# A change to a kernel

A Trainium2 kernel in raw Bass. Each change is traced through the code before it is run; then its result is given, and at the end why.

## The inputs

From the reference program:

~~~python
D_MODEL = 2048
BATCH = 1
SEQ = 256
DEPTH = 1
DEC_BATCH = 8
DEC_SEQ = 1
PAST_LEN = 2048
PAGE_SIZE = 128
D_MIX = D_MODEL
D_S5 = D_MIX // 2
D_M2 = D_MIX - D_S5
S5_CH = 16
S5_GROUPS = D_S5 // S5_CH
S5_N = 64
M2_HEADDIM = 64
M2_HEADS = D_M2 // M2_HEADDIM
M2_NGROUPS = 2
M2_DSTATE = 128
M2_CONV = 4
M2_CHUNK = 128
M2_CONV_DIM = D_M2 + 2 * M2_NGROUPS * M2_DSTATE
D_IN_PROJ = D_S5 + D_M2 + M2_CONV_DIM + M2_HEADS
MEM_LEN = 256
XA_HEADS = 4
XA_HEADDIM = D_MODEL // XA_HEADS
MOE_GROUPS = 4
MOE_PER_GROUP = 8
MOE_EXPERTS = MOE_GROUPS * MOE_PER_GROUP
MOE_TOPK = 2
MOE_FF = D_MODEL // 8
RMS_EPS = 1e-6
kernel_name = 'hymba_s5_ssd_hmoe_decode_step'
~~~

The reference program's inputs, by name, type and shape:

~~~text
x_prompt: float32 [1, 256, 2048]
x_sample: float32 [8, 1, 2048]
mem_prompt: float32 [1, 256, 2048]
state_s5_re: float32 [1, 8, 64, 64]
state_s5_im: float32 [1, 8, 64, 64]
state_ssm: float32 [1, 8, 16, 64, 128]
state_conv: float32 [1, 8, 3, 1536]
cache_mem_k: float32 [1, 8, 256, 4, 512]
cache_mem_v: float32 [1, 8, 256, 4, 512]
norm_mix_w: float32 [1, 2048]
w_in: float32 [1, 2048, 3600]
s5_a_re: float32 [1, 64, 64]
s5_a_im: float32 [1, 64, 64]
s5_log_dt: float32 [1, 64]
s5_b_re: float32 [1, 64, 64, 16]
s5_b_im: float32 [1, 64, 64, 16]
s5_c_re: float32 [1, 64, 16, 64]
s5_c_im: float32 [1, 64, 16, 64]
s5_d: float32 [1, 1024]
s5_glu_w: float32 [1, 1024, 1024]
s5_glu_b: float32 [1, 1024]
s5_norm_w: float32 [1, 1024]
m2_conv_w: float32 [1, 4, 1536]
m2_conv_b: float32 [1, 1536]
m2_dt_bias: float32 [1, 16]
m2_a_log: float32 [1, 16]
m2_d: float32 [1, 16]
m2_norm_w: float32 [1, 1024]
w_out: float32 [1, 2048, 2048]
norm_xa_w: float32 [1, 2048]
norm_mem_w: float32 [1, 2048]
xa_wq: float32 [1, 2048, 2048]
xa_wk: float32 [1, 2048, 2048]
xa_wv: float32 [1, 2048, 2048]
xa_wo: float32 [1, 2048, 2048]
norm_ffn_w: float32 [1, 2048]
router_coarse_w: float32 [1, 2048, 4]
router_coarse_b: float32 [1, 4]
router_fine_w: float32 [1, 2048, 32]
router_fine_b: float32 [1, 32]
moe_w_gate: float32 [1, 32, 2048, 256]
moe_w_up: float32 [1, 32, 2048, 256]
moe_w_down: float32 [1, 32, 256, 2048]
norm_final_w: float32 [2048]
~~~

## The kernel

This version passes the check below. Parts that the changes do not touch are left out, as marked.

~~~python
from contextlib import ExitStack
import math
import concourse.bass as bass
from concourse import mybir
F32, I32, BF16 = mybir.dt.float32, mybir.dt.int32, mybir.dt.bfloat16
ALU = mybir.AluOpType
ACT = mybir.ActivationFunctionType
AX = mybir.AxisListType
P = 128
D = 2048
KB = D // P
TP, TS = 256, 8
# ... lines 13 to 50 left out
    def __init__(self, sem, n=0):
        self.sem, self.base, self.n = sem, n, n
# ... lines 53 to 61 left out
    def at(self, count):
        return self.base + count
# ... lines 64 to 67 left out
def build(nc, I, O):
    Signal.every, Signal.spare = [], []
    ctx = ExitStack()
    with ctx, nc.allow_non_contiguous_dma(reason="small parameters, loaded once"):
# ... lines 72 to 82 left out
        S, H = SH[:, 0:6144], SH[:, 6144:6144 + 28 * T]
        M = sb("M", [P, 8192 + KB * T])
# ... lines 85 to 192 left out
        def put_unit(sp, pair, j):
            e = pair * 2 + j % 2
            if j < 4:
                half = j // 2
                for w, name in enumerate(("moe_w_gate", "moe_w_up")):
# ... lines 198 to 328 left out
        with nc.Block() as block:
            @block.sync
            def _(sp):
# ... lines 332 to 344 left out
                for i, name in enumerate(("state_s5_re", "state_s5_im")):
                    load(h0rows[:, i], I[name][0].rearrange("(a b) (t g) n -> (b t) a (g n)", a=2, g=2), s5_in)
                for i, name in enumerate(("s5_b_re", "s5_b_im")):
                    load(braw[:, i], I[name][0].rearrange("(t a) n c -> (a n) t c", a=2), s5_in)
                load_through(sp, 3)
                for i, name in enumerate(("s5_c_re", "s5_c_im")):
# ... lines 351 to 420 left out
            def _(pe):
# ... lines 422 to 448 left out
                def s5_rows():
# ... lines 450 to 455 left out
                    for i, r in enumerate((r_mag, r_turn, r_cor, r_coi, r_ar, r_ai, r_nai)):
# ... lines 457 to 543 left out
            def _(dve):
# ... lines 545 to 603 left out
                for i, (c1, c2, op) in enumerate(((COR, COI, ALU.subtract), (COI, COR, ALU.add))):
# ... lines 605 to 798 left out
        def s5_sync(sp):
# ... lines 800 to 803 left out
            for i, (name, sname) in enumerate((("p_s5_re", "s_s5_re"), ("p_s5_im", "s_s5_im"))):
# ... lines 805 to 1086 left out
  fout.rearrange("p (k n) -> p k n", n=P)).then_inc(fin_stored.sem, fin_stored.up(16))
# ... lines 1088 to 1258 left out
            def _(dve):
# ... lines 1260 to 1266 left out
                for i, src in enumerate((dtk, da)):
# ... lines 1268 to 1377 left out
                for i, (root, x, y, w, done) in enumerate(((root_m2, z, z, m2_wc, m2_normed), (root_s5, sig, u, s5_wc, s5_normed))):
# ... lines 1379 to 1481 left out
        (q_done, q_taken, qt_done, part_ready, rest_ready, qrow_done, qrow_taken, sscore, small_taken, sst_done,
# ... lines 1483 to 1497 left out
        with nc.Block() as block:
# ... lines 1499 to 1543 left out
            def _(pe):
# ... lines 1545 to 1635 left out
                def sums():
                    pe.wait_ge(squares.sem, squares.at(1))
                    parts = (sqA[:, 0, :], last_square)
                    for a in range(2):
                        for i, x in enumerate(parts):
                            nc.tensor.matmul(ps[:, 7, a:a + 1], x[:, a * P:(a + 1) * P], ones[:, 0:1],
                                             start=(i == 0), stop=(i == 1))
                    for i, x in enumerate(parts):
# ... lines 1644 to 1703 left out
            def _(dve):
                st = stepper(dve, "dve")
                v = nc.vector
                def query_rest(h):
# ... lines 1708 to 1712 left out
                    dve.sem_inc(rest_ready.sem, rest_ready.up())
                    n = 96
                    dve.wait_ge(part_ready.sem, part_ready.at(3 * h + 2))
                    v.tensor_tensor(q_rest[n:P, :], q_rest[n:P, :], q_parts[n:P, h % 2, :], ALU.subtract).then_inc(
                        rest_ready.sem, rest_ready.up())
# ... lines 1718 to 1786 left out
            def _(act):
# ... lines 1788 to 1794 left out
                def query_split(h):
# ... lines 1796 to 1799 left out
                    act.wait_ge(rest_ready.sem, rest_ready.at(2 * h + 1))
                    nc.scalar.copy(q_parts[64:P, h % 2, :], q_rest[64:P, :]).then_inc(part_ready.sem, part_ready.up())
                    act.wait_ge(rest_ready.sem, rest_ready.at(2 * h + 2))
# ... lines 1803 to 1865 left out
        Signal.retire((q_done, q_taken, qt_done, part_ready, rest_ready, qrow_done, qrow_taken, sscore, small_taken,
# ... lines 1867 to 1903 left out
        (rw_in, fine_in, wo_done, weighted, xtok_done, part_ready, rest_ready, second_ready, third_ready,
# ... lines 1905 to 1937 left out
        w_row = unit(0)[:, 0:D]
        y_sums = work[:, 4204:4216].rearrange("p (a k) -> p a k", a=3)
        y_root = work[:, 4216:4219]
        y_warm = work[:, 4220:4221]
        ROW_BLOCKS = ((0, 0), (0, 1), (1, 0), (1, 1), (0, 2), (2, 0), (2, 1), (1, 2), (2, 2), (3, 2), (3, 0), (3, 1))
        ROW_BANKS = (2, 3, 4, 5, 6, 7, 0, 1)
        OUT_PIECES = ((0, 0), (1, 0), (2, 0), (0, 1), (1, 1), (2, 1))
        (w_row_in, x_final, y_done, y_squared, y_weighted, y_rooted, y_scale, scaled_v, scaled_s, scaled_p,
         out_stored) = (signal(f"final_{n}") for n in (
             "weight_row_loaded", "x_block_ready", "rows_transposed", "rows_squared", "rows_weighted", "root_ready",
             "scale_ready", "second_rows_scaled", "first_rows_scaled", "sample_rows_scaled", "outputs_stored"))
        with nc.Block() as block:
            @block.sync
            def _(sp):
                first, n = G["xa_wo"]
                sp.dma_start(rw[:, :, 0:4], by_rows(I["router_coarse_w"][0])).then_inc(rw_in.sem, rw_in.up(16))
                sp.dma_start(rw[:, :, 4:36], by_rows(I["router_fine_w"][0])).then_inc(fine_in.sem, fine_in.up(16))
                load_through(sp, first + n)
                for j in (4, 5):
                    put_unit(sp, 0, j)
                for j in range(4):
                    sp.wait_ge(*used(first + n - NS + j))
                    put_unit(sp, 0, j)
                with sp.Fori(0, PAIRS - 1) as it:
                    for j in range(UNITS):
                        sp.wait_ge(unit_used.sem, unit_used.at(j + 1 + it * UNITS))
                        put_unit(sp, it + 1, j)
                sp.wait_ge(unit_used.sem, unit_used.at((PAIRS - 1) * UNITS + 1))
                sp.dma_start(w_row, I["norm_final_w"].rearrange("(o n) -> o n", o=1).to_broadcast([P, D])).then_inc(
                    w_row_in.sem, w_row_in.up(16))
                for n, (a, half) in enumerate(OUT_PIECES):
                    cols2 = slice(1024 * half, 1024 * half + 1024)
                    done = scaled_v if a == 1 else scaled_s if a == 0 else scaled_p
                    sp.wait_ge(done.sem, done.at(half + 1))
                    if a < 2:
                        sp.dma_start(O["y_prompt"][0][a * P:(a + 1) * P, cols2], yrows[:, a, cols2]).then_inc(
                            out_stored.sem, out_stored.up(16))
                    else:
                        sp.dma_start(O["y_sample"].rearrange("b s n -> (b s) n")[:, cols2],
                                     yrows[0:TS, 2, cols2]).then_inc(out_stored.sem, out_stored.up(16))
                sp.wait_ge(out_stored.sem, out_stored.at(96))
            @block.gpsimd
            def _(pool):
                st = stepper(pool, "pool")
                gp = nc.gpsimd
                st(gp.iota(places_i, pattern=[[1, CAP]], base=0, channel_multiplier=0))
                st(gp.tensor_copy(places, places_i))
                gp.tensor_copy(eye_b, ident[:, :]).then_inc(eye_ready.sem, eye_ready.up())
                gp.tensor_copy(ones_b, ones[:, :]).then_inc(eye_ready.sem, eye_ready.up())
                gp.tensor_copy(tri_b, tri[:, :]).then_inc(eye_ready.sem, eye_ready.up())
                st(gp.memset(pick_s, 0.0))
                for e in range(2):
                    gp.tensor_copy(pick_s[:, 64 * e + CAP:64 * e + SLOTS], ident[0:TS, 0:TS]).then_inc(
                        eye_ready.sem, eye_ready.up())
                for k in range(1, KB - 1):
                    pool.wait_ge(squares.sem, squares.at(k + 1))
                    if k > 1:
                        pool.wait_ge(squares_added.sem, squares_added.at(k - 1))
                    gp.tensor_tensor(sq[:, 0, :], sq[:, 0, :], sq[:, k, :], ALU.add).then_inc(
# ... lines 1997 to 2004 stand in the diff
                pool.wait_ge(st_taken.sem, st_taken.at(1))
                gp.memset(xg[:, :, :, :, SLOTS:WIDE].rearrange("p b k e t -> p (b k e) t"), 0.0).then_inc(
                    sample_slots.sem, sample_slots.up())
                for b in range(3):
                    for e in range(2):
                        gp.tensor_copy(xg[:, b, :, e, CAP:SLOTS], xsT).then_inc(sample_slots.sem, sample_slots.up())
                pool.wait_ge(y_scale.sem, y_scale.at(2))
                pool.wait_ge(y_weighted.sem, y_weighted.at(12))
                for half in range(2):
                    y = yrows[0:TS, 2, 1024 * half:1024 * half + 1024]
                    gp.tensor_scalar(y, y, y_root[0:TS, 2:3], None, ALU.mult).then_inc(scaled_p.sem, scaled_p.up())
            @block.tensor
            def _(pe):
                first = G["xa_wo"][0]
                def logits(k):
                    if k == 0:
                        pe.wait_ge(rw_in.sem, rw_in.n)
                        pe.wait_ge(fine_in.sem, fine_in.n)
                    pe.wait_ge(weighted.sem, weighted.at(k + 1))
                    mm = nc.tensor.matmul(ps[0:36, 4, 0:T], rw[:, k, :], xw[:, k, :], start=(k == 0),
                                          stop=(k == KB - 1))
                    if k == KB - 1:
                        mm.then_inc(rows_done.sem, rows_done.up())
                def tokens_by_row(n):
                    a, k4 = n % 2, n // 2
                    if n >= 2:
                        pe.wait_ge(rest_ready.sem, rest_ready.at(n - 1))
                    pe.wait_ge(weighted.sem, weighted.at(4 * k4 + 4))
                    for k in range(4 * k4, 4 * k4 + 4):
                        mm = nc.tensor.transpose(ps[:, 5 + n % 2, (k % 4) * P:(k % 4 + 1) * P],
                                                 xw[:, k, a * P:(a + 1) * P], ident[:, :])
                    mm.then_inc(xtok_done.sem, xtok_done.up())
                def samples_by_row(k4):
                    if k4:
                        pe.wait_ge(strow_taken.sem, strow_taken.at(k4))
                    for k in range(4 * k4, 4 * k4 + 4):
                        mm = nc.tensor.transpose(ps[0:TS, 7, (k % 4) * P:(k % 4 + 1) * P], xw[:, k, TP:T], ident[:, :])
                    mm.then_inc(strow_done.sem, strow_done.up())
                for k in range(KB):
                    g, o = first + k // 2, k % 2
                    if o == 0:
                        pe.wait_ge(*loaded(g))
                    if k >= 4:
                        pe.wait_ge(block_taken.sem, block_taken.at(8 + k - 3))
                    w = slot(g).rearrange("p (k n) -> p k n", n=256)
                    for d in range(KB):
                        mm = nc.tensor.matmul(ps[:, k % 4, 0:T], w[:, d, o * P:(o + 1) * P], xn[:, d, :],
                                              start=(d == 0), stop=(d == KB - 1))
                    which = wo_done if o == 0 else slab_used
                    mm.then_inc(which.sem, which.up())
                    if k == 4:
                        pe.wait_ge(eye_ready.sem, eye_ready.at(5))
                        nc.tensor.matmul(ps[:, 7, 504:504 + TS], pick_s, pick_s[:, CAP:SLOTS], start=True,
                                         stop=True).then_inc(ss_done.sem, ss_done.up())
                    if k >= 2:
                        logits(k - 2)
                    if k >= 5 and (k - 5) % 4 < 2:
                        tokens_by_row(2 * ((k - 5) // 4) + (k - 5) % 4)
                    if k >= 6 and k % 4 == 2:
# ... lines 2064 to 2071 left out
                for a in range(3):
                    n = P if a < 2 else TS
                    for i, x in enumerate(parts):
# ... lines 2075 to 2100 left out
                with pe.If(crowd > CAP):
# ... lines 2102 to 2105 left out
                                                 gates_tok[0:n, a].rearrange("p g j -> p (g j)"), ident[0:n, 0:n])
                    mm.then_inc(gt_done.sem, 1)
                    pe.wait_ge(gt_taken.sem, gt_taken.at(1))
                    pe.wait_ge(second_ready.sem, second_ready.at(8))
                    pe.wait_ge(third_ready.sem, third_ready.at(8))
                    pe.wait_ge(st_taken.sem, st_taken.at(1))
                    for a in range(3):
                        n = P if a < 2 else TS
                        mm = nc.tensor.matmul(ps[:, 3, a * P:a * P + n], root[0:n, a:a + 1].to_broadcast([n, P]),
                                              ident[0:n, 0:n], start=True, stop=True)
                    mm.then_inc(xn_done.sem, 1)
                    for k in range(KB):
                        if k >= 4:
                            pe.wait_ge(xn_taken.sem, xn_taken.at(k - 2))
                        for a in range(2):
                            for part in range(3):
                                mm = nc.tensor.matmul(ps[:, 4 + k % 4, a * P:(a + 1) * P],
                                                      x_parts[part][:, a, k * P:(k + 1) * P], eye_b,
                                                      start=(part == 0), stop=(part == 2))
                        mm.then_inc(xn_done.sem, 1)
                    pe.wait_ge(xn_taken.sem, xn_taken.at(KB + 2))
                    for e in range(EXPERTS):
                        if e >= 4:
                            pe.wait_ge(gb_taken.sem, gb_taken.at(e - 3))
                        nc.tensor.matmul(ps[:, 4 + e % 4, 0:T], ident[0:32, e:e + 1].to_broadcast([32, P]),
                                         gT, start=True, stop=True).then_inc(gb_done.sem, gb_done.up())
                    pe.wait_ge(gb_taken.sem, gb_taken.at(EXPERTS))
                    with pe.Fori(0, PAIRS) as it:
                        for e in range(2):
                            pe.wait_ge(unit_loaded[e].sem, it * 32 + 32)
                            pe.wait_ge(unit_loaded[2 + e].sem, it * 32 + 32)
                            for which in range(2):
                                if which == 0:
                                    pe.wait_ge(silu_ready.sem, silu_ready.at(2 * e + 2 + it * 4))
                                else:
                                    pe.wait_ge(mid_ready.sem, mid_ready.at(e + 1 + it * 2))
                                for f in range(2):
                                    for k in range(KB):
                                        w = gate_up_unit(e, k // 8)[:, which, k % 8, f * P:(f + 1) * P]
                                        mm = nc.tensor.matmul(ps[:, 2 * which + f, 0:T], w, xn[:, k, :],
                                                              start=(k == 0), stop=(k == KB - 1))
                                    mm.then_inc(half_done.sem, 1)
                        pe.wait_ge(half_done.sem, half_done.at(8 + it * 8))
                        pe.sem_inc(unit_used.sem, 4)
                        pe.wait_ge(unit_loaded[4].sem, it * 16 + 16)
                        pe.wait_ge(unit_loaded[5].sem, it * 16 + 16)
                        pe.wait_ge(mid_ready.sem, mid_ready.at(3 + it * 2))
                        for d in range(KB):
                            pe.wait_ge(down_taken.sem, down_taken.at(d + 1 + it * 16))
                            for j in range(4):
                                mm = nc.tensor.matmul(ps[:, 4 + d % 4, 0:T],
                                                      down_unit(j // 2)[:, j % 2, d * P:(d + 1) * P],
                                                      mid_d[:, j, :], start=(j == 0), stop=(j == 3))
                            mm.then_inc(down_done.sem, 1)
                        pe.wait_ge(down_done.sem, down_done.at(16 + it * 16))
                        pe.sem_inc(unit_used.sem, 2)
                def last_bank(d):
                    return (6, 7, 0, 1)[d % 4]
                def gather(q, half):
# ... lines 2165 to 2170 stand in the diff
                    for n in range(4 * half, 4 * half + 4):
                        f = 8 * q + n
                        if f >= 2:
                            pe.wait_ge(fill_taken.sem, fill_taken.at(2 * (f - 1)))
                        for k in range(2 * n, 2 * n + 2):
                            for part in range(3):
                                for a in range(2):
                                    mm = nc.tensor.matmul(
                                        ps[:, 6 + f % 2, (k % 2) * 4 * CAP:(k % 2 + 1) * 4 * CAP],
                                        x_parts[part][:, a, k * P:(k + 1) * P],
                                        picked[:, q % 2, a, :, 0:CAP],
                                        start=(part == 0 and a == 0), stop=(part == 2 and a == 1))
                        mm.then_inc(fill_done.sem, 1)
                def gate_up(p):
                    pe.wait_ge(fill_taken.sem, fill_taken.at(16 * (p // 2 + 1)))
                    if p:
                        pe.wait_ge(g_mid_ready.sem, g_mid_ready.at(p))
                    else:
                        pe.wait_ge(sample_slots.sem, sample_slots.at(7))
                    for half in range(2):
                        for e in range(2):
                            pe.wait_ge(unit_loaded[2 * half + e].sem, 32 * (p + 1))
                        for k in range(8 * half, 8 * half + 8):
                            for e in range(2):
                                mm = nc.tensor.matmul(ps[64 * e:64 * e + 64, 0, :], xg[:, p % 3, k, e, :],
                                                      gate_up_unit(e, half)[:, :, k % 8, :],
                                                      start=(k == 0), stop=(k == KB - 1), tile_position=(0, 64 * e))
                                if k % 8 == 7:
                                    mm.then_inc(unit_used.sem, 1)
                def scatter(p):
                    last = p == PAIRS - 1
                    if not last:
                        pe.wait_ge(outs_taken.sem, outs_taken.at(4 * p + 4))
                    for d in range(KB):
                        if last and d % 4 == 0:
                            pe.wait_ge(outs_taken.sem, outs_taken.at(4 * p + d // 4 + 1))
                        if d >= 4:
                            if last:
                                pe.wait_ge(x_final.sem, x_final.at(d - 3))
                            else:
                                pe.wait_ge(scatter_taken.sem, scatter_taken.at(16 * p + d - 3))
                        for i in range(3):
                            mm = nc.tensor.matmul(ps[:, last_bank(d) if last else 2 + d % 4, 0:T],
                                                  out_parts[i][:, d * P:(d + 1) * P],
                                                  slot_of[:, p % 2, :], start=(i == 0), stop=(i == 2))
                        mm.then_inc(scatter_done.sem, 1)
                def slots(p):
                    pe.wait_ge(picked_ready.sem, picked_ready.at(p // 2 + 1))
                    if p == 0:
                        pe.wait_ge(scl_ready.sem, scl_ready.at(1))
                    else:
                        pe.wait_ge(midt_taken.sem, midt_taken.at(p))
                    e = 2 * (p % 2)
                    own = [picked[:, p // 2 % 2, a, e:e + 2, :].rearrange("p e t -> p (e t)") for a in range(2)]
                    for a in range(2):
                        nc.tensor.matmul(ps[:, 1, a * P:(a + 1) * P], own[a], eye_b, start=True, stop=True)
                    for a in range(3):
                        n = P if a < 2 else TS
                        mm = nc.tensor.matmul(ps[:, 1, TP:TP + 12], own[a] if a < 2 else pick_s,
                                              scl[0:n, a, 2 * p:2 * p + 2, :].rearrange("p e c -> p (e c)"),
                                              start=(a == 0), stop=(a == 2))
                    mm.then_inc(slots_done.sem, 1)
                def middle(p):
                    pe.wait_ge(g_mid_ready.sem, g_mid_ready.at(p + 1))
                    for f in range(2):
                        mm = nc.tensor.transpose(ps[:, 1, f * P:(f + 1) * P], g_mid[:, f * P:(f + 1) * P], ident[:, :])
                    mm.then_inc(midt_done.sem, 1)
                def down(p):
                    pe.wait_ge(unit_loaded[4].sem, 16 * (p + 1))
                    pe.wait_ge(unit_loaded[5].sem, 16 * (p + 1))
                    pe.wait_ge(midt_taken.sem, midt_taken.at(p + 1))
                    for n in range(4):
                        if p:
                            pe.wait_ge(scatter_taken.sem, scatter_taken.at(16 * p - 3 + n))
                        for f in range(2):
                            for e in range(2):
                                mm = nc.tensor.matmul(ps[64 * e:64 * e + 64, 2 + n, :],
                                                      g_midT[:, f * P + 64 * e:f * P + 64 * e + 64],
                                                      down_unit(e)[:, f, 512 * n:512 * n + 512],
                                                      start=(f == 0), stop=(f == 1), tile_position=(0, 64 * e))
                                if n == 3 and f == 1:
                                    mm.then_inc(unit_used.sem, 1)
                        if n < 3:
                            mm.then_inc(outs_done.sem, 1)
                with pe.Else():
                    gather(0, 0)
                    gather(0, 1)
                    slots(0)
                    for p in range(PAIRS):
                        gate_up(p)
                        if p:
                            scatter(p - 1)
                        middle(p)
                        if p // 2 < QUADS - 1:
                            gather(p // 2 + 1, p % 2)
                        if p + 1 < PAIRS:
                            slots(p + 1)
                        down(p)
                    scatter(PAIRS - 1)
                for n, (k4, a) in enumerate(ROW_BLOCKS):
                    rows = P if a < 2 else TS
                    pe.wait_ge(x_final.sem, x_final.at(4 * k4 + 4 if n < 4 else KB))
                    if n >= 8:
                        pe.wait_ge(y_weighted.sem, y_weighted.at(n - 7))
                    for k in range(4 * k4, 4 * k4 + 4):
                        mm = nc.tensor.transpose(ps[0:rows, ROW_BANKS[n % 8], (k % 4) * P:(k % 4 + 1) * P],
                                                 XT[:, k, a * P:a * P + rows], ident[:, :])
                    mm.then_inc(y_done.sem, y_done.up())
            @block.scalar
            def _(act):
                def first_part(n):
# ... lines 2282 to 2289 stand in the diff
                    act.wait_ge(strow_done.sem, strow_done.at(k4 + 1))
                    nc.scalar.copy(xs_tok[:, :, 32 * k4:32 * k4 + 32], tok_bank(7, TS)).then_inc(
                        strow_taken.sem, strow_taken.up())
                for k in range(KB):
                    act.wait_ge(block_taken.sem, block_taken.at(8 + k + 1))
                    nc.scalar.activation(xw[:, k, :], XT[:, k, :], ACT.Copy, scale=w_ffn[:, k:k + 1]).then_inc(
                        weighted.sem, weighted.up())
                    nc.scalar.activation(sq[:, k, :] if k < KB - 1 else last_square, XT[:, k, :], ACT.Square).then_inc(
                        squares.sem, squares.up())
                    if k == KB - 1:
                        act.wait_ge(rows_done.sem, rows_done.at(1))
                        nc.scalar.copy(lgT, ps[0:36, 4, 0:T]).then_inc(rows_taken.sem, rows_taken.up())
                        act.wait_ge(r_sums.sem, r_sums.at(1))
                        nc.scalar.activation(root[:, 0:2], ps[:, 1, 0:2], ACT.Sqrt, scale=1.0 / D,
                                             bias=eps_c[:, 0:1])
                        nc.scalar.activation(root[0:TS, 2:3], ps[0:TS, 1, 2:3], ACT.Sqrt, scale=1.0 / D,
                                             bias=eps_c[0:TS, 0:1]).then_inc(r_root.sem, r_root.up())
                    if k >= 5 and (k - 5) % 4 < 2:
                        first_part(2 * ((k - 5) // 4) + (k - 5) % 4)
                    if k >= 6 and (k - 6) % 4 < 2:
                        second_part(2 * ((k - 6) // 4) + (k - 6) % 4)
                    if k >= 7 and k % 4 == 3:
# ... lines 2312 to 2326 stand in the diff
                    act.sem_inc(silu_ready.sem, 2)
                    with act.Fori(0, PAIRS) as it:
                        for e in range(2):
                            for f in range(2):
                                act.wait_ge(half_done.sem, half_done.at(4 * e + f + 1 + it * 8))
                                if f == 0:
                                    act.wait_ge(sg_gated.sem, sg_gated.at(e + 1 + it * 2))
                                nc.scalar.activation(sg[:, e, f, :], ps[:, f, 0:T], ACT.Silu).then_inc(
                                    silu_ready.sem, 1)
                def take_gathered(q, half):
                    for n in range(4 * half, 4 * half + 4):
                        f = 8 * q + n
                        act.wait_ge(fill_done.sem, fill_done.at(f + 1))
                        filled = ps[:, 6 + f % 2, 0:8 * CAP].rearrange("p (k e t) -> p k e t", k=2, e=4)
                        for c in range(2):
                            nc.scalar.copy(xg[:, (2 * q + c) % 3, 2 * n:2 * n + 2, :, 0:CAP],
                                           filled[:, :, 2 * c:2 * c + 2, :]).then_inc(fill_taken.sem, 1)
                def silu(p):
                    act.wait_ge(unit_used.sem, unit_used.at(6 * p + 4))
                    act.wait_ge(slots_taken.sem, slots_taken.at(p + 1))
                    if p:
                        act.wait_ge(g_mid_ready.sem, g_mid_ready.at(p))
                    nc.scalar.activation(g_silu, ps[:, 0, 0:FF], ACT.Silu,
                                         scale=slot_scale[:, p % 2, 0:1]).then_inc(g_silu_ready.sem, 1)
                def take_transposes(p):
                    act.wait_ge(midt_done.sem, midt_done.at(p + 1))
                    nc.scalar.copy(g_midT, ps[:, 1, 0:2 * P]).then_inc(midt_taken.sem, 1)
                def second_of_down(p, n):
                    act.wait_ge(outs_rest.sem, outs_rest.at(4 * p + n + 1))
                    nc.scalar.copy(out_parts[1][:, 512 * n:512 * n + 512],
                                   out_rest[:, 512 * n:512 * n + 512]).then_inc(outs_second.sem, 1)
                def take_down(p):
                    for n in range(4):
                        if n < 3:
                            act.wait_ge(outs_done.sem, outs_done.at(3 * p + n + 1))
                        else:
                            act.wait_ge(unit_used.sem, unit_used.at(6 * p + 6))
                        if p:
                            act.wait_ge(scatter_done.sem, scatter_done.at(16 * p))
                        nc.scalar.copy(out_parts[0][:, 512 * n:512 * n + 512], ps[:, 2 + n, :]).then_inc(outs_first.sem, 1)
                        if p == PAIRS - 1 and n:
                            second_of_down(p, n - 1)
                    for n in range(3 if p == PAIRS - 1 else 0, 4):
                        second_of_down(p, n)
                with act.Else():
                    take_gathered(0, 0)
                    take_gathered(0, 1)
                    for p in range(PAIRS):
                        silu(p)
                        take_transposes(p)
                        if p // 2 < QUADS - 1:
                            take_gathered(p // 2 + 1, p % 2)
                        take_down(p)
                act.wait_ge(y_scale.sem, y_scale.at(1))
                nc.scalar.activation(y_warm, eps_c[:, 0:1], ACT.Sqrt, scale=1.0 / D, bias=eps_c[:, 0:1])
                for n, (k4, a) in enumerate(ROW_BLOCKS):
                    rows = P if a < 2 else TS
                    act.wait_ge(y_done.sem, y_done.at(n + 1))
                    nc.scalar.activation(yrows[0:rows, a, 512 * k4:512 * k4 + 512], ps[0:rows, ROW_BANKS[n % 8], :],
                                         ACT.Square, accum_out=y_sums[0:rows, a, k4:k4 + 1]).then_inc(
# ... lines 2387 to 2396 left out
            def _(dve):
                st = stepper(dve, "dve")
                v = nc.vector
                tt = v.tensor_tensor
                three = lambda lo, n: rt[:, lo:lo + 3 * n].rearrange("p (a n) -> p a n", a=3)
                ce, cm, ohg, rank, t24, m = three(0, 4), three(12, 1), three(16, 4), three(32, 8), three(256, 8), \
                    three(60, 1)
                lf, oh1, oh2, m1, m2, e2 = three(128, 8), three(160, 8), three(192, 8), three(90, 1), \
                    three(93, 1), three(96, 1)
                g1, g2, gc = three(100, 1), three(104, 1), three(108, 1)
                big = rt[:, 300:396].rearrange("p (a g j) -> p a g j", a=3, g=GROUPS_X)
                def wide(x, n):
                    return x.to_broadcast([P, 3, n])
                def first_max(out, x, mx, n):
                    st(v.tensor_reduce(mx, x, AX.X, ALU.max))
                    st(tt(out, x, wide(mx, n), ALU.is_equal))
                    st(tt(out, out, rank[:, :, 0:n], ALU.mult))
                    st(v.tensor_reduce(m, out, AX.X, ALU.max))
                    st(tt(out, out, wide(m, n), ALU.is_equal))
                def rest(n):
                    if n >= 2:
                        dve.wait_ge(second_ready.sem, second_ready.at(n - 1))
                        if n >= 4:
                            dve.wait_ge(third_ready.sem, third_ready.at(n - 1))
                    dve.wait_ge(part_ready.sem, part_ready.at(n + 1))
                    tt(x_rest[:, n % 2], tok_bank(5 + n % 2), tok_block(x_parts[0], n), ALU.subtract).then_inc(
                        rest_ready.sem, rest_ready.up())
                def third_part(n):
                    dve.wait_ge(second_ready.sem, second_ready.at(n + 1))
                    tt(tok_block(x_parts[2], n), x_rest[:, n % 2], tok_block(x_parts[1], n), ALU.subtract).then_inc(
                        third_ready.sem, third_ready.up())
                st(v.memset(lg, 0.0))
                st(v.memset(root, 1.0))
                v.memset(y_sums, 1.0).then_inc(y_scale.sem, y_scale.up())
                for i in range(8):
                    ins = v.memset(rank[:, :, i:i + 1], 8.0 - i)
                st(ins)
                first = G["xa_wo"][0]
                for k in range(KB):
                    if k == 5:
                        dve.wait_ge(ss_done.sem, ss_done.at(1))
                        for b in range(2):
                            v.tensor_copy(slot_of[:, b, TP:T], ps[:, 7, 504:504 + TS]).then_inc(
                                ss_taken.sem, ss_taken.up())
                    if k % 2 == 0:
                        dve.wait_ge(wo_done.sem, wo_done.at(k // 2 + 1))
                    else:
                        dve.wait_ge(*used(first + k // 2))
                    tt(XT[:, k, :], XT[:, k, :], ps[:, k % 4, 0:T], ALU.add).then_inc(block_taken.sem, block_taken.up())
                    if k >= 5 and (k - 5) % 4 < 2:
                        rest(2 * ((k - 5) // 4) + (k - 5) % 4)
                    if k >= 7 and (k - 7) % 4 < 2:
                        third_part(2 * ((k - 7) // 4) + (k - 7) % 4)
                dve.wait_ge(r_root.sem, r_root.at(1))
                st(v.reciprocal(root, root))
                dve.wait_ge(lg_done.sem, lg_done.at(1))
                for a in range(3):
                    n = P if a < 2 else TS
                    ins = v.scalar_tensor_tensor(lg[0:n, a, :], ps[0:n, 0, 36 * a:36 * a + 36], root[0:n, a:a + 1],
                                                 r_b[0:n, :], ALU.mult, ALU.add)
                st(ins)
# ... lines 2458 to 2470 stand in the diff
                st(v.scalar_tensor_tensor(t24, oh1, -3.0e38, lf, ALU.mult, ALU.add))
                first_max(oh2, t24, m2, 8)
                tt(e2, m2, m1, ALU.subtract).then_inc(r_arg.sem, r_arg.up())
                st(tt(t24, oh1, oh2, ALU.add))
                for a in range(2):
# ... lines 2476 to 2481 stand in the diff
                   chosen.rearrange("p a g j -> p a (g j)"), ALU.mult)
                st(v.tensor_reduce(busiest_f, ps[:, 2, 64:96], AX.X, ALU.max))
                v.tensor_copy(busiest, busiest_f).then_inc(busiest_ready.sem, busiest_ready.up())
                st(v.tensor_scalar(place, place, 1.0, None, ALU.subtract))
                def pick(q):
                    v.tensor_tensor(picked[:, q % 2, :, :, 0:CAP], places.unsqueeze(1).unsqueeze(1).to_broadcast([P, 2, 4, CAP]),
                                    place[:, :, 4 * q:4 * q + 4].unsqueeze(3).to_broadcast([P, 2, 4, CAP]),
# ... lines 2489 to 2494 stand in the diff
                st(v.tensor_scalar(g1, e2, 1.0, None, ALU.add))
                st(tt(g1, g1, gc, ALU.mult))
                st(v.reciprocal(g1, g1))
                st(tt(g2, g1, e2, ALU.mult))
                st(tt(oh1, oh1, wide(g1, 8), ALU.mult))
                st(tt(oh2, oh2, wide(g2, 8), ALU.mult))
                st(tt(oh1, oh1, oh2, ALU.add))
                for a in range(3):
                    ins = tt(gates_tok[:, a], oh1[:, a, :].unsqueeze(1).to_broadcast([P, 4, 8]),
                             ohg[:, a, :].unsqueeze(2).to_broadcast([P, 4, 8]), ALU.mult)
                ins.then_inc(gate_ready.sem, gate_ready.up())
                dve.wait_ge(gate_ready.sem, gate_ready.at(1))
                by_row = root.unsqueeze(2).to_broadcast([P, 3, EXPERTS])
                v.tensor_copy(rg[:, :, :, 0], by_row)
                st(tt(rg[:, :, :, 1], gates_te, by_row, ALU.mult))
                flat = lambda x: x.rearrange("p a e w -> p (a e w)")
                part = [scl.rearrange("p a e (w q) -> p (a e w) q", q=3)[:, :, i] for i in range(3)]
                st(v.tensor_copy(part[0], flat(rg)))
                st(tt(flat(rg_rest), flat(rg), part[0], ALU.subtract))
                st(v.tensor_copy(part[1], flat(rg_rest)))
                tt(part[2], flat(rg_rest), part[1], ALU.subtract).then_inc(scl_ready.sem, scl_ready.up())
                dve.wait_ge(busiest_ready.sem, busiest_ready.at(1))
                crowd = dve.value_load(busiest[0:1, 0:1], min_val=0, max_val=TP)
                with dve.If(crowd > CAP):
                    dve.wait_ge(gt_done.sem, gt_done.at(1))
                    v.tensor_copy(gT, ps[0:32, 2, 0:T]).then_inc(gt_taken.sem, 1)
                    dve.wait_ge(xn_done.sem, xn_done.at(1))
                    v.tensor_copy(rstd[:, 0:T], ps[:, 3, 0:T]).then_inc(xn_taken.sem, 1)
                    dve.wait_ge(xn_taken.sem, xn_taken.at(1))
                    for k in range(KB):
                        dve.wait_ge(xn_done.sem, xn_done.at(k + 2))
                        v.tensor_tensor(xn[:, k, 0:TP], ps[:, 4 + k % 4, 0:TP], rstd[:, 0:TP], ALU.mult).then_inc(
                            xn_taken.sem, 1)
                    dve.wait_ge(st_taken.sem, st_taken.at(1))
                    dve.wait_ge(sample_slots.sem, sample_slots.at(7))
                    v.tensor_tensor(xn[:, :, TP:T], xsT, rstd[:, TP:T].unsqueeze(1).to_broadcast([P, KB, TS]),
                                    ALU.mult).then_inc(xn_taken.sem, 1)
                    for e in range(EXPERTS):
                        dve.wait_ge(gb_done.sem, gb_done.at(e + 1))
                        v.tensor_copy(Gb[:, e, :], ps[:, 4 + e % 4, 0:T]).then_inc(gb_taken.sem, gb_taken.up())
                    dve.wait_ge(gb_taken.sem, gb_taken.at(EXPERTS))
                    dve.sem_inc(sg_gated.sem, 2)
                    dve.sem_inc(mid_ready.sem, 1)
                    dve.sem_inc(down_taken.sem, 4)
                    with dve.Fori(0, PAIRS) as it:
                        for e in range(2):
                            s = sg[:, e]
                            dve.wait_ge(silu_ready.sem, silu_ready.at(2 * e + 4 + it * 4))
                            gate = Gb[:, bass.ds(it * 2 + e, 1), :].to_broadcast([P, 2, T])
                            v.tensor_tensor(s, s, gate, ALU.mult).then_inc(gated_s.sem, 1)
                            dve.wait_ge(gated_s.sem, gated_s.at(e + 1 + it * 2))
                            dve.wait_ge(half_done.sem, half_done.at(4 * e + 4 + it * 8))
                            v.tensor_tensor(mid_d[:, 2 * e:2 * e + 2, :], s, ps[:, 2:4, 0:T], ALU.mult).then_inc(
                                mid_ready.sem, 1)
                            dve.wait_ge(mid_ready.sem, mid_ready.at(e + 2 + it * 2))
                            dve.sem_inc(sg_gated.sem, 1)
                        for d in range(KB):
                            dve.wait_ge(down_done.sem, down_done.at(d + 1 + it * 16))
                            v.tensor_tensor(XT[:, d, :], XT[:, d, :], ps[:, 4 + d % 4, 0:T],
# ... lines 2554 to 2609 left out
                for n, (k4, a) in enumerate(ROW_BLOCKS):
# ... lines 2611 to 2642 left out
~~~

## The check

Each version is built for the chip and then run in the instruction-level simulator with its race detector on. The run must end, and the outputs must be finite and agree with the reference within bounds. A version can fail by a data race, a semaphore race, a deadlock, NaN or inf, wrong values, a read of memory that it has not written, or a refusal by the build. The simulator fills memory that was never written with NaN and refuses most reads of bytes that still belong to an earlier tile. The race detector takes semaphore waits and drains, with what follows from them, as order. Queue order serves between TensorE's matmuls and transposes, except in the row-tile case below; on another engine it does not order a compute instruction's write after an earlier compute instruction's read, whatever the distance. It also counts as data races, when nothing orders them, two engines on one PSUM bank and 32-partition quadrant, reads included; two matmuls from different row tiles of one tiling mode into one bank and quadrant; and two Pool instructions in which different Q7 cores both read or both write the same 16 partitions, the cores being counted from each operand's start partition. A wait on an engine's compute instruction covers its earlier compute instructions. Most reads of SBUF or PSUM bytes last written under another tensor's name are refused, padding included.

## Change 1, to the kernel above

~~~diff
--- before.py
+++ after.py
@@ -1997,8 +1997,8 @@
                         squares_added.sem, squares_added.up())
                 pool.wait_ge(rows_done.sem, rows_done.at(1))
                 gp.memset(picked[:, :, :, :, CAP:WIDE], 0.0).then_inc(picks_zeroed.sem, picks_zeroed.up())
-                for n in (6, 7):
-                    pool.wait_ge(second_ready.sem, second_ready.at(n + 1))
+                for i, n in enumerate((7, 6)):
+                    pool.wait_ge(second_ready.sem, second_ready.at(7 + i))
                     gp.tensor_tensor(tok_block(x_parts[2], n), x_rest[:, n % 2], tok_block(x_parts[1], n),
                                      ALU.subtract).then_inc(third_ready.sem, third_ready.up())
                 pool.wait_ge(chosen_ready.sem, chosen_ready.at(1))
@@ -2165,6 +2165,7 @@
                     if half == 0:
                         pe.wait_ge(picked_ready.sem, picked_ready.at(q + 1))
                         if q == 0:
+                            pe.wait_ge(rest_ready.sem, rest_ready.at(8))
                             pe.wait_ge(second_ready.sem, second_ready.at(8))
                             pe.wait_ge(third_ready.sem, third_ready.at(8))
                             pe.wait_ge(st_taken.sem, st_taken.at(1))
@@ -2282,8 +2283,8 @@
                     act.wait_ge(xtok_done.sem, xtok_done.at(n + 1))
                     nc.scalar.copy(tok_block(x_parts[0], n), tok_bank(5 + n % 2)).then_inc(
                         part_ready.sem, part_ready.up())
-                def second_part(n):
-                    act.wait_ge(rest_ready.sem, rest_ready.at(n + 1))
+                def second_part(n, rests=None):
+                    act.wait_ge(rest_ready.sem, rest_ready.at(rests or n + 1))
                     nc.scalar.copy(tok_block(x_parts[1], n), x_rest[:, n % 2]).then_inc(
                         second_ready.sem, second_ready.up())
                 def sample_rows(k4):
@@ -2312,15 +2313,15 @@
                         sample_rows((k - 7) // 4)
                 first_part(6)
                 first_part(7)
-                second_part(6)
-                second_part(7)
                 sample_rows(3)
                 act.wait_ge(r_arg.sem, r_arg.at(1))
                 nc.scalar.activation(rt[:, 0:12], rt[:, 0:12], ACT.Exp).then_inc(r_exp.sem, r_exp.up())
                 act.wait_ge(r_arg.sem, r_arg.at(2))
                 nc.scalar.activation(rt[:, 96:99], rt[:, 96:99], ACT.Exp).then_inc(r_exp.sem, r_exp.up())
+                second_part(7, 7)
                 act.wait_ge(st_done.sem, st_done.at(1))
                 nc.scalar.copy(xsT.rearrange("p k b -> p (k b)"), ps[:, 7, 0:P]).then_inc(st_taken.sem, st_taken.up())
+                second_part(6, 8)
                 act.wait_ge(busiest_ready.sem, busiest_ready.at(1))
                 crowd = act.value_load(busiest[0:1, 0:1], min_val=0, max_val=TP)
                 with act.If(crowd > CAP):
@@ -2458,13 +2459,11 @@
                 third_part(5)
                 first_max(ohg, lg[:, :, 0:4], cm, 4)
                 tt(ce, lg[:, :, 0:4], wide(cm, 4), ALU.subtract).then_inc(r_arg.sem, r_arg.up())
-                rest(6)
                 fine = lg[:, :, 4:36].rearrange("p a (g j) -> p a g j", g=GROUPS_X)
                 for a in range(3):
                     ins = tt(big[:, a], fine[:, a], ohg[:, a, :].unsqueeze(2).to_broadcast([P, 4, 8]), ALU.mult)
                 st(ins)
                 st(tt(lf, big[:, :, 0, :], big[:, :, 1, :], ALU.add))
-                rest(7)
                 st(tt(lf, lf, big[:, :, 2, :], ALU.add))
                 st(tt(lf, lf, big[:, :, 3, :], ALU.add))
                 first_max(oh1, lf, m1, 8)
@@ -2476,6 +2475,7 @@
                     ins = tt(chosen[:, a], t24[:, a, :].unsqueeze(1).to_broadcast([P, 4, 8]),
                              ohg[:, a, :].unsqueeze(2).to_broadcast([P, 4, 8]), ALU.mult)
                 ins.then_inc(chosen_ready.sem, chosen_ready.up())
+                rest(7)
                 dve.wait_ge(counts_done.sem, counts_done.at(1))
                 dve.wait_ge(chosen_ready.sem, chosen_ready.at(1))
                 tt(place, ps[:, 2, 0:64].rearrange("p (a e) -> p a e", a=2),
@@ -2489,6 +2489,7 @@
                                     ALU.is_equal).then_inc(picked_ready.sem, 1)
                 dve.wait_ge(picks_zeroed.sem, picks_zeroed.at(1))
                 pick(0)
+                rest(6)
                 dve.wait_ge(r_exp.sem, r_exp.at(1))
                 st(v.tensor_reduce(gc, ce, AX.X, ALU.add))
                 dve.wait_ge(r_exp.sem, r_exp.at(2))
~~~

### Trace

1. The diff, hunk by hunk.
- Pool: third parts of token blocks go 7 then 6, with waits `second_ready.at(7)` and `at(8)`; touches `x_rest`, `x_parts[1]`, `x_parts[2]`, `third_ready`.
- PE `gather(0, 0)`: an added wait `rest_ready.at(8)`.
- ACT `second_part`: optional count `rests` for the wait.
- ACT: `second_part(6)`, `second_part(7)` leave their place; 7 follows the second Exp with count 7, and 6 follows the `xsT` copy with count 8.
- DVE: `rest(6)`, `rest(7)` leave the softmax part.
- DVE: `rest(7)` follows `chosen_ready`.
- DVE: `rest(6)` follows `pick(0)`.

2. Counts of `rest_ready`. In the DVE loop `rest` runs at k = 5, 6, 9, 10, 13, 14 with n = 0 to 5, leaving 6. `rest(7)` then makes 7 and `rest(6)` makes 8. ACT's `second_part(7, 7)` waits for 7, which only `rest(7)` supplies. `second_part(6, 8)` waits for 8, supplied by `rest(6)`. In `rests or n + 1`, both given values are nonzero; earlier calls keep n + 1. Each reader gets its own half: `x_rest[:, 1]` for 7 and `x_rest[:, 0]` for 6.

3. Counts of `second_ready` and `third_ready`. ACT gives `second_ready` 1 to 6 for n = 0 to 5, in the loop at k = 6, 7, 10, 11, 14, 15. Block 7 makes 7, block 6 makes 8. Pool's pair (i=0, n=7) waits for 7, and (i=1, n=6) for 8, so both match. DVE's `third_part` runs at k = 7, 8, 11, 12, 15 for n = 0 to 4, with 5 afterwards, making 6; Pool then makes 7 and 8.

4. Does `rest(7)` overwrite a live half? The last user of half 1 is block 5. Its waits are `second_ready.at(6)` and `third_ready.at(6)`, exactly `second_part(5)` and `third_part(5)`. For `rest(6)` on half 0, the last user is block 4: waits are 5 and 5, covering both readers. Pool reads half 1 for block 7 while DVE writes half 0, which are disjoint columns of `x_rest`.

5. Can a wait be met by the wrong increment, now that `third_ready` has two incrementing engines? Pool's 7 follows `second_ready` 7, which follows `rest_ready` 7, which is `rest(7)`, and that had already waited for `third_ready` 6. So `rest(6)` waiting for 5 stands behind a count of at least 6 made by DVE alone. No other increment can substitute.

6. PSUM. `rest(6)` reads bank 5 and `rest(7)` bank 6, both later than before. Their data come from `tokens_by_row(6)` and `(7)`, ordered through `part_ready.at(7)` and `at(8)`, which follow ACT's reads of the same banks. Which PE writes follow?
- In the Else branch, `gather` writes 6 and 7. The first matmul now waits for `rest_ready.at(8)`, covering both reads.
- In the If branch, bank 2 and bank 3 are written first. Banks 4 to 7 follow `second_ready.at(8)`, whose source waited for `rest_ready` 8.
- Count results are read from bank 2, logits from bank 0, sums from bank 1, samples from bank 7. ACT's `xsT` copy of bank 7 may overlap `rest(7)` on bank 6 or `rest(6)` on bank 5; the Trainium skill's PSUM page makes collisions a matter of bank and quadrant, so different banks are free.
The PE lines 2075 to 2100 are left out; nothing printed puts a result in bank 5 or 6 there.

7. Deadlock, followed from the latest items.
- `rest(7)` needs `part_ready` 8, from `first_part(7)` on ACT, which sits before all moved ACT waits. That needs `xtok_done` 8, whose PE transposes wait for `rest_ready.at(6)`, already 6 from the loop.
- ACT's two Exps need `r_arg` 1 and 2, both before `rest(7)` on DVE.
- `second_part(7)` needs `rest(7)`, which precedes DVE's wait for `counts_done`. No dependence on counts arises.
- `rest(6)` needs `pick(0)`, hence `counts_done` and `picks_zeroed`. Pool's memset for the latter precedes its third parts, waiting only for `rows_done`.
- ACT's `st_taken` now follows `rest(7)`; Pool's wait for it comes after the third parts, and these need `rest(6)`. DVE does not wait for `st_taken` before `rest(6)`. Printed PE waits on it are in the branches only.
- PE at `gather` waits for 8, 8, 8 and `st_taken`; DVE reaches `rest(6)` before its `r_exp` waits and branch. No cycle closes in the printed lines.

8. Waits lost with the removed calls. DVE's softmax work no longer stands behind `part_ready` 7 and 8. Its printed scratch `big`, `lf`, `oh1`, `t24` lies in `rt` columns 128 to 395, not in the blocks ACT splits. ACT's Exps touch `rt[:, 0:12]` and `rt[:, 96:99]`, guarded by `r_arg`. `tt(ce, ...)` no longer has `rest(6)` behind it, but the next instructions read `ohg`, finished through `first_max`'s `st` calls, and write `big`. The last add into `lf` stays behind `st`. `chosen`, whose allocation is left out, is also written between the old and new places without the former `part_ready` 8.

9. Does `x_rest` meet something written meanwhile? Pool's third parts had no DVE wait against `picked`, `place` or `scl` before either, so `x_rest` was already live beside those writes. `xsT` likewise was written while Pool could still read `x_rest`. Pool's `xg` memset comes after its own wait for `second_ready` 8, and `rest(6)` precedes that count.

10. Pool's two subtractions write different blocks of `x_parts[2]`, with the same partitions per core, so no core crosses partitions. Operands are SBUF only, legal for Pool. Values per block are unchanged, since each rest, second and third part pairs the same n.

11. Weighing. No wrong count, live overwrite or cycle was found. The riskiest new access is the late read of bank 6 by `rest(7)` and bank 5 by `rest(6)` beside PE's next phase; `pe.wait_ge(rest_ready.sem, rest_ready.at(8))` closes it in the gather branch and `second_ready.at(8)` in the other. The remaining doubt is the unprinted PE section and the place of `chosen`. The forecast is a pass.

Verdict before the run: it passes the check (chance of passing: 88 in 100).

### Result

The version passed the check. It also gave the right result on a Trainium2 chip.

## Why change 1 passed

A near version failed with a data race:

~~~text
RaceCondition: Single-core race (core 0)
READ(M) without proper synchronization with prior op WRITE(M) which is Activation instruction #689, but this READ is only synchronized with Activation instructions through #688.
Prior Instruction I-10669 : ACT TensorCopy wait:S[input_columns0_loaded]>=33 out=[dt.bfloat16@M_set+4192:[[24832, 128], [128, 16], [1, 32]]] in=[dt.float32@work_set+2824:[[4240, 128], [1, 512]]]  update:S[ssd_y_taken]++1
[cut]
~~~

From that version to this one:

~~~diff
--- before.py
+++ after.py
@@ -2166,13 +2166,10 @@
                         pe.wait_ge(picked_ready.sem, picked_ready.at(q + 1))
                         if q == 0:
-                            pe.wait_ge(rest_ready.sem, rest_ready.at(7))
-                            pe.wait_ge(second_ready.sem, second_ready.at(6))
-                            pe.wait_ge(third_ready.sem, third_ready.at(6))
+                            pe.wait_ge(rest_ready.sem, rest_ready.at(8))
+                            pe.wait_ge(second_ready.sem, second_ready.at(8))
+                            pe.wait_ge(third_ready.sem, third_ready.at(8))
                             pe.wait_ge(st_taken.sem, st_taken.at(1))
                     for n in range(4 * half, 4 * half + 4):
                         f = 8 * q + n
-                        if f == 6:
-                            pe.wait_ge(second_ready.sem, second_ready.at(8))
-                            pe.wait_ge(third_ready.sem, third_ready.at(8))
                         if f >= 2:
                             pe.wait_ge(fill_taken.sem, fill_taken.at(2 * (f - 1)))
~~~

The late blocks 6 and 7 are the risk: their second parts now come from `second_part(7, 7)` and `second_part(6, 8)`, and their third parts from Pool. `gather` reads `x_parts[part][:, a, k * P:(k + 1) * P]`. From k = 0 this already touches them, because a token block is spread over all of D: `xs_tok[:, :, 32 * k4:32 * k4 + 32]` shows the pattern for the sample rows, and the message shows `[128, 16], [1, 32]`, sixteen runs of 32 at a step of 128. Its offset 4192 is 32·128 + 96, which fits k4 = 3, so block 6 or 7. The ACT order points to block 6: `second_part(6, 8)` comes straight after the `xsT` copy, and the near version waited for that copy through `st_taken`, which fits "only synchronized with Activation instructions through #688".

The near version started with `second_ready.at(6)` and asked for 8 only at `f == 6`, as if k = 12 to 15 alone held those blocks. Its message names an ACT copy from 512 fp32 columns into `M` and a read synchronized only through #688. The reader is cut, but the repair changes only waits in `gather` and passes, so the reader is a `gather` matmul that runs before the near version's wait at `f == 6`. Here `second_ready.at(8)` and `third_ready.at(8)` stand before the first matmul, so all eight second parts and all eight third parts are complete. The rule is from the message and the check: a read must be ordered by a wait after the write on another engine. `rest_ready.at(8)` orders the moved reads of banks 5 and 6, but `second_ready.at(8)` already implies it, since `second_part(6, 8)` waits for that count; `gather` itself writes only banks 6 and 7. Dropping that wait alone: not run.

The trace in hindsight. The forecast was right. Steps 3 and 7 hold the deciding counts: eight `second_ready`, eight `third_ready`, and `gather` waiting for both. The trace never tested which blocks the first gather matmul reads, and step 11 calls the PSUM reads riskiest, while the near version failed on `M`. Step 5's "now that `third_ready` has two incrementing engines" is false: Pool and DVE both incremented it before, since Pool's loop already handled n = 6 and 7. Step 6's remark that ACT's `xsT` copy may overlap `rest(7)` is also false, though harmless: `second_part(7, 7)` stands before that copy on ACT and waits for `rest(7)`; only `rest(6)` can overlap it. Steps 6, 8, 9 and 11 lean in part on left-out lines (PE 2075 to 2100, the places of `chosen` and `x_rest`); the pass settles those doubts for the simulator, and the separate chip run gave the right result.

To carry over. When producers of blocks are moved later and a consumer's wait is kept or split, work out from the access pattern which blocks the consumer's first read touches; with interleaved blocks, the first slice can need the last block.
